# A change to a kernel

A Trainium2 kernel in raw Bass. Each change is traced through the code before it is run; then its result is given, and at the end why.

## The inputs

From the reference program:

~~~python
D_MODEL = 1024
BATCH = 1
SEQ = 512
DEPTH = 1
EPS = 1e-6
A_HEADS = 4
A_DK = 48
A_DV = 96
A_LOWRANK = 16
A_GATE_TAU = 16.0
A_CHUNK = 64
B_HEADS = 6
B_HEAD_DIM = 64
IDX_HEADS = 4
IDX_DIM = 32
B_TOPK_MAX = 256
B_QBLOCK = 32
C_HEADS = 6
C_HEAD_DIM = 64
C_PATTERNS = ((128, 1), (512, 4), (2048, 16))
C_QBLOCK = 128
D_WIDTH = 384
D_BLOCKS = 8
D_CONV = 4
D_C = 8.0
REL_BUCKETS = 32
REL_MAX_DIST = 2048
N_SOFTMAX_HEADS = B_HEADS + C_HEADS
N_BRANCH = 4
BRANCH_WIDTH = 384
MOE_GROUPS = 4
MOE_EXPERTS_PER_GROUP = 4
N_EXPERTS = MOE_GROUPS * MOE_EXPERTS_PER_GROUP
MOE_TOPK = 2
MOE_HIDDEN = 512
IN_SPLITS = (A_HEADS * A_DK, A_HEADS * A_DK, A_HEADS * A_DV, A_HEADS * A_DV, A_LOWRANK,
             B_HEADS * B_HEAD_DIM, B_HEADS * B_HEAD_DIM, B_HEADS * B_HEAD_DIM,
             IDX_HEADS * IDX_DIM, IDX_DIM, IDX_HEADS,
             C_HEADS * C_HEAD_DIM, C_HEADS * C_HEAD_DIM, C_HEADS * C_HEAD_DIM,
             D_WIDTH, D_WIDTH)
IN_TOTAL = sum(IN_SPLITS)
~~~

The reference program's inputs, by name, type and shape:

~~~text
x: float32 [1, 512, 1024]
w_in: float32 [1, 1024, 4404]
a_w2: float32 [1, 16, 192]
a_b2: float32 [1, 192]
a_gain: float32 [1, 384]
conv_w: float32 [1, 4, 384]
conv_b: float32 [1, 384]
lru_wr: float32 [1, 8, 48, 48]
lru_br: float32 [1, 384]
lru_wi: float32 [1, 8, 48, 48]
lru_bi: float32 [1, 384]
lru_lambda: float32 [1, 384]
w_gate: float32 [1, 4, 1024, 1024]
b_gate: float32 [1, 4, 1024]
w_branch: float32 [1, 4, 384, 1024]
w_out: float32 [1, 1024, 1024]
rel_bias: float32 [32, 12]
norm1: float32 [1, 1024]
norm2: float32 [1, 1024]
norm_f: float32 [1024]
moe_wrg: float32 [1, 1024, 4]
moe_brg: float32 [1, 4]
moe_wre: float32 [1, 1024, 16]
moe_bre: float32 [1, 16]
moe_wg: float32 [1, 16, 1024, 512]
moe_wu: float32 [1, 16, 1024, 512]
moe_wd: float32 [1, 16, 512, 1024]
~~~

## The kernel

This version passes the check below. Parts that the changes do not touch are left out, as marked.

~~~python
import math
from contextlib import ExitStack
import numpy as np
import concourse.bass as bass
from concourse import mybir
F32 = mybir.dt.float32
F16 = mybir.dt.float16
U32 = mybir.dt.uint32
I32 = mybir.dt.int32
ALU = mybir.AluOpType
ACT = mybir.ActivationFunctionType
AX = mybir.AxisListType
P = 128
T = 512
NT = T // P
D = 1024
KD = D // P
# ... lines 18 to 30 left out
GROUPS, EPG = 4, 4
NE = GROUPS * EPG
HID = 512
KH = HID // P
CAP = 96
# ... lines 36 to 38 left out
W16 = 1024.0
LAST = 2
# ... lines 41 to 47 stand in the diff
SKEW = 16
STEP = P // SKEW
# ... lines 50 to 62 left out
CHUNKS, CEND = [], {}
# ... lines 64 to 111 left out
STEPS = []
# ... lines 113 to 117 left out
ROUTED = NE - LAST
_at = STEPS.index(("u", ROUTED, 0))
STEPS[_at:_at + 4] = STEPS[_at + 2:_at + 4] + STEPS[_at:_at + 2]
CUT = STEPS.index(("d", NE - 1, 0))
def steps_to(kind, e):
    return STEPS.index((kind, e, 1)) + 1
def rel_bucket(dist):
    exact = BUCKETS // 2
    if dist < exact:
        return dist
# ... lines 128 to 134 stand in the diff
    sq[:, 0:P] = np.eye(P)
    r = np.arange(P)
    same = (r[:, None] // A_CHUNK) == (r[None, :] // A_CHUNK)
    sq[:, P:2 * P] = same & (r[None, :] >= r[:, None])
# ... lines 139 to 151 stand in the diff
    for j in range(n):
        dist = T - 1 - j
# ... lines 154 to 160 left out
    sel = np.zeros((2, 2 * HEADS), np.float32)
# ... lines 162 to 164 left out
def build(nc, d, out):
    ctx = ExitStack()
    with ctx:
        sems = {}
        def S(name):
            if name not in sems:
                sems[name] = ctx.enter_context(nc.semaphore(name))
            return sems[name]
        arena = ctx.enter_context(nc.sbuf_tensor("arena", [P, 49292], F32))
        def view(at, *shape):
            n = int(np.prod(shape))
            v = arena[:, at:at + n]
            if len(shape) == 2:
                v = v.rearrange("p (a b) -> p a b", b=shape[1])
            elif len(shape) == 3:
                v = v.rearrange("p (a b c) -> p a b c", b=shape[1], c=shape[2])
            return v
# ... lines 182 to 186 left out
        XS = 13312
        xs = view(XS, NT, D)
# ... lines 189 to 217 left out
        GR = 40076
# ... lines 219 to 233 left out
        hg = view(9216, NT, D)
# ... lines 235 to 245 left out
        EARLY, READY = 5, 10
        NS, NW = len(STAGE), len(SPLIT)
        SLOT = [*range(READY), *range(FIRST), READY, *range(FIRST, READY - 2), READY + 1]
        for _c in range(len(SLOT), len(STEPS)):
# ... lines 250 to 253 left out
            return max((i + 1 for i in range(c) if SLOT[i] == SLOT[c]), default=0)
        stage = [arena[:, STAGE[i]:STAGE[i] + CHUNK] for i in SLOT]
# ... lines 256 to 264 stand in the diff
        onehot_T = [arena[:, XS + 1536 + 256 * i:XS + 1536 + 256 * (i + 1)].bitcast(F16) for i in range(LAST)]
        yout = [arena[:, 9216 + D * i:9216 + D * (i + 1)] for i in range(2)]
        hgT = [[view(19456 + 512 * i + 256 * j, KH * CAP // 2).bitcast(F16) for j in range(2)] for i in range(2)]
        yg = [view(STAGE[SLOT[len(STEPS) - NS + t]], 2, D) for t in range(NT)]
        nf, nf_dense = arena[:, 48268:48268 + D], arena[:, 8192:8192 + D]
        y16 = [[arena[:, 9216 + D * i + 512 * j:9216 + D * i + 512 * (j + 1)].bitcast(F16) for j in range(2)] for i in range(2)]
        tok_iota = arena[:, 32768:32768 + T]
# ... lines 272 to 281 stand in the diff
        relb = sb("relb", [BUCKETS + 2, 2 * HEADS])
        NROW = 74
        rows = sb("rows", [NROW, P])
        cols = sb("cols", [P, NROW])
# ... lines 286 to 292 stand in the diff
        ones = sb("ones", [P, 1])
        eps = sb("eps", [P, 1])
        stat = sb("stat", [P, 4, NT])
        wa2 = sb("wa2", [A_RANK, 4 * 64])
        gain = sb("gain", [P, W])
        iw = sb("iw", [P, NT, IDX_HEADS])
        m8 = sb("m8", [P, 8])
        nmx = sb("nmx", [P, 4])
        lsum = sb("lsum", [P, 2, HEADS])
        rl = sb("rl", [P, 2, HEADS])
        ostat = sb("ostat", [P, NT * A_HEADS])
        wr = sb("wr", [P, KD, GROUPS + NE])
        rbias = sb("rbias", [P, GROUPS + NE])
        rt = sb("rt", [P, 16, NT, 4])
        gates = sb("gates", [P, NT, NE])
        rlog = sb("rlog", [P, NT, GROUPS + NE])
        beat = sb("beat", [P, 2, NT * (GROUPS + 1), EPG * EPG])
        beat_flat = beat[:, :, :, :].rearrange("p a b c -> p (a b c)")
# ... lines 311 to 322 stand in the diff
        sel16 = ctx.enter_context(nc.sbuf_tensor("sel16", [P, NT, NE], F16))
        selj = sb("selj", [P, 2, NT, NE])
        rank = ctx.enter_context(nc.sbuf_tensor("rank", [P, NT, NE], F16))
# ... lines 326 to 332 stand in the diff
        fits = ctx.enter_context(nc.sbuf_tensor("fits", [1, 1], I32))
        ps = [ctx.enter_context(nc.psum_tensor(f"bank{i}", [P, 512], F32)) for i in range(8)]
        main, aux, lgb = ps[0:2], ps[2:4], ps[4:6]
        oa_bank = ((ps[6], ps[7]), (ps[4], ps[5]))
# ... lines 337 to 352 stand in the diff
        def pad_columns(half_):
            return half_.rearrange("p (k a c) -> p k a c", a=2, c=64)
# ... lines 355 to 361 left out
        def split_views(c, halves):
            kind, _, _, width = CHUNKS[c]
# ... lines 364 to 378 left out
        def _(sp_):
            for t in range(NT):
                sp_.dma_start(xs[:, t, :], d["x"][0, t * P:(t + 1) * P, :]).then_inc(S(f"tokens_in{t}"), 16)
            def mixer_load(c):
                kind, name, col, width = CHUNKS[c]
                if c >= CS:
                    sp_.wait_ge(S("c_split"), c - CS + 1)
# ... lines 386 to 401 left out
            def stage_load(c):
                kind, e, hf = STEPS[c]
                k = 2 if kind == "d" else 4
                src = d["moe_w" + kind][0, e][k * P * hf:k * P * (hf + 1), :]
                src = src.rearrange("(k p) n -> p k n", k=k) if kind == "d" else src.rearrange("(p k) n -> p k n", k=k)
                sp_.dma_start(stage[c].rearrange("p (k n) -> p k n", k=k), src).then_inc(S(f"stage_landed{SLOT[c]}"), 16)
            for c in range(NC_):
                if c == CEND["early"] + 9:
                    sp_.wait_ge(S("o_done"), 2 * NT)
                    sp_.dma_start(hres, d["x"][0].rearrange("(t p) n -> p t n", p=P)).then_inc(S("xres_landed"), 16)
                    for e in range(EARLY):
                        stage_load(e)
                if CEND["cv"] + AHEAD <= c < CEND["cv"] + 2 * AHEAD:
                    i = c - CEND["cv"] - AHEAD
                    nothing = bass.AP(d["c_tab"].tensor, d["c_tab"].offset + (BUCKETS + 2) * (T + P), [(0, 2 * P), (1, D)])
                    sp_.dma_start(y_rows[2 * P * i:2 * P * (i + 1), :], nothing).then_inc(S(f"tokens_in{i}"), 16)
                mixer_load(c)
# ... lines 419 to 441 stand in the diff
                    sp_.wait_ge(S(f"y_stored{i}"), 16 * (ROUTED // 2))
                for t in range(NT):
                    sp_.wait_ge(S("split_done"), len(STEPS) - NS + t + 1)
# ... lines 445 to 455 stand in the diff
                        sp_.wait_ge(S("e_used"), e - 1)
                    s = e % 2
                    for w, name in ((wg, "moe_wg"), (wu, "moe_wu"), (wd, "moe_wd")):
                        sp_.dma_start(w[s], d[name][0, e].rearrange("(k p) n -> p k n", p=P)
                                      ).then_inc(S(f"e_landed{s}"), 16)
            for t in range(NT):
                sp_.wait_ge(S("y_done"), t + 1)
                sp_.dma_start(out[0, t * P:(t + 1) * P, :], onorm[:, t, :]).then_inc(S("stored"), 16)
            sp_.wait_ge(S("stored"), 16 * NT)
        @block.gpsimd
        def _(pool):
            pool.dma_start(cst[:, :], d["c_sq"][:, 0:NCST]).then_inc(S("cst_landed"), 16)
            pool.memset(rows[:, :], 0.0).then_inc(S("pool_step"), 1)
# ... lines 469 to 471 left out
            pool.dma_start(spread, d["c_sq"][:, NCST:]).then_inc(S("btab_landed"), 16)
            pool.memset(bd, 0.0).then_inc(S("pool_step"), 1)
            pool.memset(wa2[:, :], 0.0).then_inc(S("pool_step"), 1)
            pool.wait_ge(S("pool_step"), 3)
# ... lines 476 to 486 left out
            pool.dma_start(gain[:, :], d["a_gain"][0:1, :].to_broadcast([P, W])).then_inc(S("mixw_landed"), 16)
# ... lines 488 to 491 left out
            pool.dma_start(rbias[:, 0:GROUPS], d["moe_brg"][0:1, :].to_broadcast([P, GROUPS])).then_inc(S("wr_landed"), 16)
            pool.dma_start(rbias[:, GROUPS:], d["moe_bre"][0:1, :].to_broadcast([P, NE])).then_inc(S("wr_landed"), 16)
            pool.dma_start(cst16[:, :], d["c_half"]).then_inc(S("wr_landed"), 16)
# ... lines 495 to 499 left out
            for br in range(2):
                h0 = HEADS * (1 - br)
                for r in range(STEP):
                    toeplitz = bass.AP(scratch.tensor, scratch.offset + h0 * P * (T + P) + P - 1 - r,
                                       [(T + P - STEP, SKEW), (P * (T + P), HEADS), (1, T)])
                    pool.dma_start(bias[r:P:STEP, h0:h0 + HEADS, :], toeplitz).then_inc(S(f"bias_landed{br}"), 16)
            pool.wait_ge(S("o_done"), 2 * NT)
            pool.dma_start(gain2, d["norm2"][0:1, :].to_broadcast([P, D])).then_inc(S("gain2_landed"), 16)
# ... lines 508 to 518 stand in the diff
                        pool.dma_start(tok_iota, d["c_tab"][BUCKETS + 4:BUCKETS + 5, 0:T].to_broadcast([P, T])
# ... lines 520 to 534 stand in the diff
                        if e >= 2:
                            pool.wait_ge(S(f"y_stored{e % 2}"), 16 * (e // 2))
                        pool.indirect_dma_start(out=y_rows, out_offset=bass.IndirectOffsetOnAxis(ap=row_of[0:CAP, e:e + 1], axis=0),
# ... lines 538 to 544 stand in the diff
            def link(ins):
                state["step"] += 1
                ins.then_inc(S("act_step"), 1)
                act.wait_ge(S("act_step"), state["step"])
# ... lines 549 to 553 left out
            def csplit(c):
                kind, name, col, width = CHUNKS[c]
# ... lines 556 to 562 left out
            act.dma_start(n1rows[:, :], d["norm1"][0].rearrange("(a b) -> a b", b=P)).then_inc(S("n1_landed"), 16)
            act.wait_ge(S("memsets"), 4)
            link(act.activation(stat[:, 2, 0:1], ones[:, 0:1], ACT.Sqrt))
            def square(t):
                act.wait_ge(S(f"tokens_in{t}"), 16)
                act.activation(view(CVR + D * t, D), xs[:, t, :], ACT.Square,
                               accum_out=stat[:, 0, t:t + 1]).then_inc(S("ss_ready"), 1)
# ... lines 570 to 578 left out
            act.wait_ge(S("pool_step"), 1)
# ... lines 580 to 600 left out
            def tile_out(dst, scale=1.0, rows_=P, n=T):
# ... lines 602 to 605 left out
                kind = CHUNKS[c][0]
                drain_main(lambda b: act.activation(dst, b[0:rows_, 0:n] if kind != "R" else
# ... lines 608 to 656 left out
            for m, dst in ((0, tr), (1, ti)):
                for c in range(KW):
                    act.wait_ge(S("lru_full"), n + 1)
                    act.activation(dst[:, c, :], aux[n % 2][:, :], ACT.Tanh, scale=0.5,
                                   bias=half[:, 32 + 3 * m + c:33 + 3 * m + c]).then_inc(S("lru_tanh"), 1)
# ... lines 662 to 672 left out
            act.activation(sq_, sq_, ACT.Sqrt).then_inc(S("lru_sqrt"), 1)
# ... lines 674 to 676 left out
            act.activation(na, na, ACT.Ln, bias=ones[:, 0:1]).then_inc(S("gla_ln"), 1)
# ... lines 678 to 711 left out
            act.activation(ostat[:, :], ostat[:, :], ACT.Sqrt, scale=1.0 / A_DV, bias=eps[:, 0:1]).then_inc(S("oa_rms"), 1)
# ... lines 713 to 778 left out
            def split(c):
                act.wait_ge(S(f"stage_landed{SLOT[c]}"), landed(c))
                if c >= NW:
                    act.wait_ge(S("chunk_used"), c - NW + 1)
                act.activation(w_hi[c % NW], stage[c], ACT.Copy, scale=WSCALE).then_inc(S("hi_done"), 1)
            act.wait_ge(S("ml_done"), KD)
# ... lines 785 to 798 stand in the diff
                    act.wait_ge(S("c_split"), NC_)
                    for i in SPLIT_AT[m]:
                        split(i)
                drain_main(lambda b, m=m: act.activation(hgT_f[:, m % 2, :], b[:, :], ACT.Copy))
                if m <= KD - AHEAD and m in SPLIT_AT:
                    for i in SPLIT_AT[m]:
                        split(i)
# ... lines 806 to 813 stand in the diff
            act.activation(rt[:, 9, :, 0], rt[:, 8, :, 0], ACT.Exp).then_inc(S("rt_exp"), 1)
            def load_nf(to):
                act.dma_start(to, d["norm_f"].rearrange("(a n) -> a n", a=1).to_broadcast([P, D])).then_inc(S("nf_landed"), 16)
            def ending():
                def rms(t):
                    act.wait_ge(S("ss_ready"), NT // 2 + t + 1)
                    act.activation(stat[:, 2, t:t + 1], stat[:, 0, t:t + 1], ACT.Sqrt, scale=1.0 / D, bias=eps[:, 0:1]
                                   ).then_inc(S("rms_ready"), 1)
                for t in range(NT):
                    act.wait_ge(S("moe_done"), t + 1)
                    act.activation(onorm[:, t, :], hres[:, t, :], ACT.Square, accum_out=stat[:, 0, t:t + 1]).then_inc(S("ss_ready"), 1)
# ... lines 825 to 827 left out
            with act.If(fit):
                def x_hi(e):
                    for j in range(2):
                        act.wait_ge(S("xgT_full"), 2 * e + j + 1)
# ... lines 832 to 834 left out
                                       ACT.Copy).then_inc(S("xhi_done"), 1)
# ... lines 836 to 841 stand in the diff
                            act.wait_ge(S("h_ready"), e)
                        act.activation(sgr, ps[2 * (e % 2)][:, 0:KH * CAP], ACT.Tanh, scale=0.5 / WSCALE).then_inc(S("sg_ready"), 1)
                        if e == NE - 1:
                            link(act.activation(stat[:, 2, 0:1], ones[:, 0:1], ACT.Sqrt))
                    if x_at(c):
                        x_hi(x_at(c))
                    if STEPS[c - 1][0] == "u" and STEPS[c - 1][2] and STEPS[c - 1][1] < NE - 1:
                        eh = STEPS[c - 1][1]
# ... lines 850 to 853 left out
                    if kind == "d" and hf:
                        act.wait_ge(S("chunk_used"), steps_to("d", e))
                        if e >= 2:
                            act.wait_ge(S(f"y_stored{e % 2}"), 16 * min(e // 2, ROUTED // 2))
                        for j in range(2):
                            if e < ROUTED:
                                act.activation(yout[e % 2][0:CAP, 512 * j:512 * (j + 1)], ps[4 + j][0:CAP, :], ACT.Copy,
                                               scale=1.0 / (WSCALE * HSCALE)).then_inc(S("y_out"), 1)
                            else:
# ... lines 863 to 876 stand in the diff
                n = 0
# ... lines 878 to 886 left out
        def _(pe):
# ... lines 888 to 937 left out
            pe.transpose(ps[7][:, 3 * P:3 * P + KD], n1rows[:, :], ident[0:KD, 0:KD]).then_inc(S("small_T"), 1)
# ... lines 939 to 1167 left out
            for m in range(KD + 2):
                if m < KD:
# ... lines 1170 to 1172 left out
                    last.then_inc(S("out_full"), 1)
                if 1 <= m <= KD:
                    pe.wait_ge(S("hg_ready"), m)
                    b = main_bank()
                    for t in range(NT):
                        last = pe.transpose(b[:, t * P:(t + 1) * P], hg[:, t, (m - 1) * P:m * P], ident)
                    main_full(last)
                if m >= 2:
# ... lines 1181 to 1184 left out
                                         start=(k == 0 and t == 0), stop=(k == KD - 1), skip_group_check=True)
                    last.then_inc(S("hgT_used"), 1)
# ... lines 1187 to 1196 stand in the diff
                for t in range(NT):
                    last = pe.matmul(near_token(e), onehot_near[e][:, t, :], told[:, t, 0:1, e],
                                     start=(t == 0), stop=(t == NT - 1))
                last.then_inc(S("token_full"), 1)
            pe.wait_ge(S("path_known"), 1)
            fit = pe.value_load(fits[:, :], min_val=0, max_val=1)
            with pe.If(fit):
                def all_tokens():
# ... lines 1205 to 1222 stand in the diff
                    pe.matmul(ps[2][:, :], w_hi[0][:, 0:P], w_hi[0][:, 0:512], start=True, stop=True)
                x_transposes(0)
                for c, (kind, e, hf) in enumerate(STEPS):
                    if kind == "d" and not hf:
# ... lines 1227 to 1230 left out
                        if 1 <= e <= ROUTED:
                            pe.wait_ge(S("y_out"), 2 * e)
                        else:
                            pe.wait_ge(S("token_read"), NEAR + 1)
                    if kind == "g":
                        pe.wait_ge(S("xlo_done"), 2 * e + hf + 1)
                        if e >= 2 and not hf:
                            pe.wait_ge(S("h_ready"), e - 1)
                    if c >= CUT:
                        pe.wait_ge(S(f"stage_landed{SLOT[c]}"), landed(c))
# ... lines 1241 to 1248 left out
                    pe.wait_ge(S("split_done"), c + 1)
# ... lines 1250 to 1278 left out
                pe.wait_ge(S("onehot_ready"), NEAR + NT + 1 + LAST)
# ... lines 1280 to 1283 left out
                for t in range(NT):
                    if t == NT - 1:
# ... lines 1286 to 1292 stand in the diff
                        last = pe.transpose(b[:, t * P:(t + 1) * P], xs[:, t, c * P:(c + 1) * P], ident)
                    main_full(last)
                pe.wait_ge(S("main_empty"), MEND["x2T"])
                n = y = 0
                for e in range(NE):
# ... lines 1298 to 1310 left out
                    if e == 0:
                        pe.wait_ge(S("token_read"), NEAR)
# ... lines 1313 to 1323 left out
        def _(dve):
            state = {"chain": "dve_step", "step": 0, "sig": {}, "chunk": 0, "main_hi": 0, "bank": MEND["ag"]}
            def link(ins):
                state["step"] += 1
                ins.then_inc(S(state["chain"]), 1)
                dve.wait_ge(S(state["chain"]), state["step"])
            def new_chain(name, sig):
                state.update(chain=name, step=0, sig=dict(sig))
            def sig(name, ins):
                n = state["sig"][name] = state["sig"].get(name, 0) + 1
                ins.then_inc(S(name), 1)
                dve.wait_ge(S(name), n)
            def tell(name, ins):
                state["sig"][name] = state["sig"].get(name, 0) + 1
                ins.then_inc(S(name), 1)
            ts, tt, stt = dve.tensor_scalar, dve.tensor_tensor, dve.scalar_tensor_tensor
            def flat(v):
                s = v.shape
                if len(s) == 3:
                    return v.rearrange("p a b -> p (a b)")
                return v
            dve.memset(ones[:, :], 1.0).then_inc(S("memsets"), 1)
# ... lines 1346 to 1617 left out
            for n, (m, b_) in enumerate(TERMS):
# ... lines 1619 to 1635 left out
                if b_ == (2 if early else 0):
                    sig("merge_done", stt(merged[:, m, :], g_, 1.0, aux[n % 2][:, :], ALU.add, ALU.mult))
                else:
                    link(stt(gterm, g_, 1.0, aux[n % 2][:, :], ALU.add, ALU.mult))
                    sig("merge_done", tt(merged[:, m, :], merged[:, m, :], gterm, ALU.add))
                if early and b_ % 2:
                    advance(PAIR0[m, b_ - 1] + AHEAD + 1)
            merged_lo(KD - 1)
            dve.wait_ge(S("xres_landed"), 16)
            def split(c):
                dve.wait_ge(S("hi_done"), c + 1)
                tell("split_done", stt(w_lo[c % NW], stage[c], WSCALE, w_hi[c % NW], ALU.mult, ALU.subtract))
            dve.wait_ge(S("gain2_landed"), 32)
            for m in range(KD):
                advance(CEND["merge"] + m + AHEAD)
                for i in SPLIT_AT.get(m - 1, ()):
                    split(i)
                dve.wait_ge(S("out_full"), m + 1)
                h_ = hres[:, :, m * P:(m + 1) * P]
                sig("h_done", stt(h_, lgb[m % 2][:, :].rearrange("p (t c) -> p t c", c=P), 1.0 / WSCALE, h_, ALU.mult, ALU.add))
                tell("hg_ready", tt(hg[:, :, m * P:(m + 1) * P], h_,
                                   gain2[:, m * P:(m + 1) * P].unsqueeze(1).to_broadcast([P, NT, P]), ALU.mult))
            dve.wait_ge(S("ssq_ready"), NT * KD)
# ... lines 1659 to 1664 stand in the diff
            wide = [P, NT * (GROUPS + 1), EPG, EPG]
            other, own = v.unsqueeze(2).to_broadcast(wide), v.unsqueeze(3).to_broadcast(wide)
            ahead, lead = (beat[:, j, :, :].rearrange("p n (i j) -> p n i j", j=EPG) for j in range(2))
            link(tt(rlog[:, :, :], ps[6][:, 0:NT * nr].rearrange("p (t n) -> p t n", n=nr),
                    stat[:, 3, :].unsqueeze(2).to_broadcast([P, NT, nr]), ALU.mult))
            link(tt(rlog[:, :, :], rlog[:, :, :], rbias[:, :].unsqueeze(1).to_broadcast([P, NT, nr]), ALU.add))
# ... lines 1671 to 1680 stand in the diff
            def R1(i, j=0):
                return rt[:, i, :, j:j + 1]
# ... lines 1683 to 1706 stand in the diff
                link(dve.tensor_reduce(R1(11), R(2), axis=AX.X, op=ALU.add))
                link(dve.reciprocal(R1(11), R1(11)))
                link(ts(R1(12), R1(9), 1.0, None, ALU.add))
# ... lines 1710 to 1726 left out
            with dve.If(fit):
                new_chain("dve_step_body", before)
                def x_lo(e):
                    for j in range(2):
                        dve.wait_ge(S("xhi_done"), 2 * e + j + 1)
                        hi, lo = (v[:, 4 * j:4 * j + 4, :].rearrange("p a b -> p (a b)") for v in xgT[e % 2])
                        tell("xlo_done", tt(lo, ps[6 + j][:, 0:4 * CAP], hi, ALU.subtract))
# ... lines 1734 to 1746 left out
                def tell_lists():
                    weights()
                    link(dve.tensor_copy(told[:, :, 1, :], selj[:, 1, :, :]))
                    for j, w in enumerate((w1, w2)):
                        link(tt(selj[:, j, :, :], selj[:, j, :, :], w.to_broadcast([P, NT, NE]), ALU.mult))
                    link(tt(gates[:, :, :], selj[:, 0, :, :], selj[:, 1, :, :], ALU.add))
                    link(ts(gates[:, :, :], gates[:, :, :], W16, None, ALU.mult))
                    link(dve.tensor_copy(told[:, :, 2, :], gates[:, :, :]))
                    tell("onehot_ready", tt(told[:, :, 3, :], gates[:, :, :], told[:, :, 2, :], ALU.subtract))
                def all_slots():
                    dve.wait_ge(S("token_full"), NEAR + 1)
                    got = ps[4][0:CAP, 0:4 * NE].rearrange("p (e a) -> p a e", a=4)
                    link(dve.tensor_copy(slotw[0:CAP, :], got[:, 2, ROUTED:]))
# ... lines 1760 to 1774 stand in the diff
                        dve.wait_ge(S("chunk_used"), steps_to("u", e))
                        b0 = 2 * (e % 2)
                        link(stt(sgr, sgr, 1.0, ps[b0][:, 0:KH * CAP], ALU.add, ALU.mult))
                        tell("h_ready", stt(hid, sgr, 0.5 * HSCALE / WSCALE ** 2, ps[b0 + 1][:, 0:KH * CAP],
                                            ALU.mult, ALU.mult))
                    if STEPS[c - 1][0] == "u" and STEPS[c - 1][2] and STEPS[c - 1][1] < NE - 1:
# ... lines 1781 to 1794 stand in the diff
                def add_last(t):
# ... lines 1796 to 1829 left out
def kernel(**inputs):
# ... lines 1831 to 1840 left out
    d["x2_rows"] = nc.dram_tensor("x2_rows", (T, D), F32, kind="Internal").ap()
# ... lines 1842 to 1846 left out
~~~

## The check

Each version is built for the chip and then run in the instruction-level simulator with its race detector on. The run must end, and the outputs must be finite and agree with the reference within bounds. A version can fail by a data race, a semaphore race, a deadlock, NaN or inf, wrong values, a read of memory that it has not written, or a refusal by the build. The simulator fills memory that was never written with NaN and refuses most reads of bytes that still belong to an earlier tile. The race detector takes semaphore waits and drains, with what follows from them, as order. Queue order serves between TensorE's matmuls and transposes, except in the row-tile case below; on another engine it does not order a compute instruction's write after an earlier compute instruction's read, whatever the distance. It also counts as data races, when nothing orders them, two engines on one PSUM bank and 32-partition quadrant, reads included; two matmuls from different row tiles of one tiling mode into one bank and quadrant; and two Pool instructions in which different Q7 cores both read or both write the same 16 partitions, the cores being counted from each operand's start partition. A wait on an engine's compute instruction covers its earlier compute instructions. Most reads of SBUF or PSUM bytes last written under another tensor's name are refused, padding included.

## Change 1, to the kernel above

~~~diff
--- before.py
+++ after.py
@@ -41,7 +41,8 @@
 AHEAD = 4
 FIRST = 5
 LOOK = 5
-WARM = 12
+WARM = 6
+PRE = 1
 NEAR = 2
 SPLIT_AT = {1: (0,), 2: (1,), 3: (2,), 5: (3, 4)}
 NOWHERE = 2 * T
@@ -128,7 +129,7 @@
     big = exact + int(np.float32(np.log(np.float32(dist) / np.float32(exact)) / np.float32(math.log(MAX_DIST / exact))
                                  * np.float32(BUCKETS - exact)))
     return min(big, BUCKETS - 1)
-NCST = 3 * P + 20
+NCST = 3 * P + 40
 PACKED = {"pack": (("alr", A_RANK), ("iw", IDX_HEADS)), "ikpack": (("ik", IDX_DIM),)}
 def constants():
     sq = np.zeros((P, NCST + P), np.float32)
@@ -139,13 +140,15 @@
     sq[:, 2 * P:3 * P] = np.where(r[None, :] > r[:, None], BIG, 0.0)
     sq[:, 3 * P:3 * P + 4] = r[:, None] + P * np.arange(NT)[None, :]
     sq[:, 3 * P + 4:3 * P + 20] = np.where(np.tril(np.ones((EPG, EPG)), -1), 0.0, np.finfo(np.float32).tiny).reshape(-1)
+    sq[:, 3 * P + 20:3 * P + 40] = np.repeat([0.5, 1.5], [EPG, NE])
     for h in range(IDX_HEADS):
         for n in range(IDX_DIM):
             sq[n % 16 + 64 * (n // 16), NCST + IDX_DIM * h + n] = 1.0
-    half = np.zeros((P, 2 * P), np.float16)
-    half[:, 0:P] = r[:, None] < r[None, :]
+    half = np.zeros((P, 2 * P + CAP), np.float16)
+    half[:, 0:P] = (r[:, None] < r[None, :]) - float(NOWHERE) * np.eye(P)
     half[:, P:2 * P] = 1.0
-    numbers = np.repeat(np.arange(1, P + 1, dtype=np.float16), NE)[None, :]
+    half[:, 2 * P:] = np.arange(CAP) - NOWHERE
+    numbers = (np.repeat(np.arange(P), NE) - NOWHERE).astype(np.float16)[None, :]
     n = T + P
     tab = np.zeros((BUCKETS + 5, n), np.float32)
     tab[BUCKETS + 4, 0:T] = np.arange(T)
@@ -256,9 +259,9 @@
         w_hi = [arena[:, a:a + CHUNK // 2].bitcast(F16) for a, _ in SPLIT]
         w_lo = [arena[:, a:a + CHUNK // 2].bitcast(F16) for _, a in SPLIT]
         gain2 = arena[:, 48268:48268 + D]
-        onehot = view(9216, NT, CAP * (NE - NEAR) // 2).bitcast(F16).rearrange("p t (c e) -> p t c e", e=NE - NEAR)
+        onehot = view(9216, NT, P * NE // 2).bitcast(F16).rearrange("p t (c e) -> p t c e", e=NE)
         slots = view(19456, P * NE // 2).bitcast(F16).rearrange("p (c e) -> p c e", e=NE)
-        xg = arena[:, 8192:8192 + D]
+        xg = [arena[:, 8192:8192 + D], arena[:, 6144:6144 + D]]
         def token_half(v):
             return v.bitcast(F16).rearrange("p (k c) -> p k c", c=CAP)
         sgr, hid = view(XS + 768, KH * CAP), view(XS + 1152, KH * CAP)
@@ -272,10 +275,10 @@
         def sb(name, shape):
             return ctx.enter_context(nc.sbuf_tensor(name, shape, F32))
         cst = sb("cst", [P, NCST])
-        tokid, beaten_by = cst[:, 3 * P:3 * P + 4], cst[:, 3 * P + 4:3 * P + 20]
+        tokid, beaten_by, place_below = cst[:, 3 * P:3 * P + 4], cst[:, 3 * P + 4:3 * P + 20], cst[:, 3 * P + 20:3 * P + 40]
         spread = view(OT[3], P)
-        cst16 = ctx.enter_context(nc.sbuf_tensor("cst16", [P, 2 * P], F16))
-        earlier, allones = cst16[:, 0:P], cst16[:, P:2 * P]
+        cst16 = ctx.enter_context(nc.sbuf_tensor("cst16", [P, 2 * P + CAP], F16))
+        earlier, allones, places16 = cst16[:, 0:P], cst16[:, P:2 * P], cst16[:, 2 * P:]
         ident, glamask, future = cst[:, 0:P], cst[:, P:2 * P], cst[:, 2 * P:3 * P]
         btab = arena[0:BUCKETS + 2, CVR + 4608:CVR + 4608 + T + P]
         bias_rows = arena[0:2 * HEADS, CVR + 5248:CVR + 5248 + T + P]
@@ -286,7 +289,7 @@
         c_norm1, c_norm2, c_bgate = cols[:, 0:8], cols[:, 8:16], cols[:, 16:48]
         c_convw, c_convb, c_br, c_bi, c_lam, c_b2 = (cols[:, 48:60], cols[:, 60:63], cols[:, 63:66], cols[:, 66:69],
                                                      cols[:, 69:72], cols[:, 72:74])
-        n1rows = sb("n1rows", [KD, P])
+        n1rows = arena[0:KD, GR + 6144:GR + 6144 + P]
         n1cols = sb("n1cols", [P, KD])
         half = sb("half", [P, 38])
         sp = sb("sp", [P, 8, 3])
@@ -311,12 +314,18 @@
         xgT = [[token_half(view(XS + 384 * j, KD * CAP // 2)) for j in range(2)],
                [token_half(beat_flat[:, 0:KD * CAP // 2]), token_half(view(39436, KD * CAP // 2))]]
         onehot_near = [v.rearrange("p (t c) -> p t c", t=NT) for v in
-                       (beat_flat[:, KD * CAP // 2:(KD + NT) * CAP // 2].bitcast(F16), view(39820, NT * CAP // 2).bitcast(F16))]
+                       (beat_flat[:, KD * CAP // 2:KD * CAP // 2 + NT * P // 2].bitcast(F16), view(39820, NT * P // 2).bitcast(F16))]
         def x_at(c):
             kind, e, hf = STEPS[c]
-            if e + 1 < NE and hf and kind == ("u" if e < NEAR else "g"):
+            if c == 0:
+                return 1
+            if c == STEPS.index(("d", 0, 0)):
+                return 2
+            if NEAR <= e < NE - 1 and hf and kind == "g":
                 return e + 1
             return None
+        def x_gathered(e):
+            return xg[1] if e == 1 else xg[0]
         place = sb("place", [P, 3, NT, GROUPS + 1, EPG])
         etop = sb("etop", [P, 2, NT, NE])
         ssq = sb("ssq", [P, NT, KD])
@@ -326,7 +335,7 @@
         total = sb("total", [P, 2])
         wsel = sb("wsel", [P, 2, NT])
         told = ctx.enter_context(nc.sbuf_tensor("told", [P, NT, 4, NE], F16))
-        slotv = sb("slotv", [P, 3, NE])
+        slotv = sb("slotv", [P, 2, NE])
         slotw = sb("slotw", [P, LAST])
         row_of = ctx.enter_context(nc.sbuf_tensor("row_of", [P, NE], U32))
         token_of = ctx.enter_context(nc.sbuf_tensor("token_of", [P, NE], U32))
@@ -337,16 +346,16 @@
         sum_bank = ((ps[2], ps[3]), (ps[6], ps[7]), (ps[4], ps[5]), (ps[0], ps[1]))
         scratch, x2_rows, y_rows = d["bias_scratch"], d["x2_rows"], d["y_rows"]
         def near_token(e):
-            return ps[7][0:CAP, e:e + 1]
+            return ps[7][:, e:e + 1]
         def y_bank(e):
             return ps[0:2] if e == NE - 1 else ps[4:6]
         MIXW = 20 + 1 + 1
         block = ctx.enter_context(nc.Block())
         def onehot_views(t):
-            return (onehot[:, t, :, :], slots[:, 0:CAP, NEAR:], rank[:, t, NEAR:].unsqueeze(1).to_broadcast([P, CAP, NE - NEAR]))
+            return (onehot[:, t, 0:CAP, :], slots[:, 0:CAP, :], rank[:, t, :].unsqueeze(1).to_broadcast([P, CAP, NE]))
         def near_views(e):
-            return (onehot_near[e], slots[:, 0:CAP, e].unsqueeze(1).to_broadcast([P, NT, CAP]),
-                    rank[:, :, e].unsqueeze(2).to_broadcast([P, NT, CAP]))
+            return (onehot_near[e][:, :, 0:CAP], places16.unsqueeze(1).to_broadcast([P, NT, CAP]),
+                    ps[5][:, 0:NT * NE].rearrange("p (t e) -> p t e", e=NE)[:, :, e].unsqueeze(2).to_broadcast([P, NT, CAP]))
         def landed_count(c):
             return 16 * sum({"branch": 2, "pack": 3, "ikpack": 2}.get(CHUNKS[j][0], 1) for j in range(c % CS, c + 1, CS))
         PACK0 = KD * 2 * A_DK
@@ -419,23 +428,28 @@
             sp_.wait_ge(S("merge_done"), 4 * KD)
             for c in range(EARLY, READY - 2):
                 stage_load(c)
-            for c in range(READY, READY + FIRST - 1):
+            for c in range(READY, READY + FIRST):
                 sp_.wait_ge(S("split_done"), splits_ahead(c))
                 stage_load(c)
-            for t in range(NT):
-                sp_.wait_ge(S("x2_ready"), t + 1)
+            for t in (NT - 1, *range(NT - 1)):
+                if t == NT - 1:
+                    sp_.wait_ge(S("rstd2_ready"), 2)
+                else:
+                    sp_.wait_ge(S("x2_ready"), t + 1)
                 sp_.dma_start(x2_rows[t * P:(t + 1) * P, :], xs[:, t, :]).then_inc(S("x2_stored"), 16)
+            sp_.wait_ge(S("xg_landed"), 16)
+            stage_load(READY - 2)
             sp_.wait_ge(S("path_known"), 1)
             fit = sp_.value_load(fits[:, :], min_val=0, max_val=1)
             with sp_.If(fit):
-                sp_.wait_ge(S("xg_landed"), 16)
-                sp_.wait_ge(S("out_full"), KD)
-                for c in (READY - 2, READY - 1, *range(READY + FIRST - 1, len(STEPS))):
+                sp_.wait_ge(S("x2_stored"), 16 * NT)
+                stage_load(READY + FIRST)
+                sp_.wait_ge(S("xgT_full"), 4)
+                stage_load(READY - 1)
+                for c in range(READY + FIRST + 1, len(STEPS)):
                     if splits_ahead(c):
                         sp_.wait_ge(S("split_done"), splits_ahead(c))
-                    elif c == READY + FIRST:
-                        sp_.wait_ge(S("x2_stored"), 16 * NT)
-                    elif c > READY:
+                    else:
                         sp_.wait_ge(S("token_full"), NEAR + 1)
                     stage_load(c)
                 for i in range(2):
@@ -445,11 +459,9 @@
                     sp_.dma_start(yg[t], y_rows.rearrange("(j t p) n -> t p j n", j=2, p=P)[t]
                                   ).then_inc(S(f"tokens_in{t}"), 16)
             with sp_.Else():
-                for i in range(READY):
-                    if i < READY - 2:
-                        sp_.wait_ge(S(f"stage_landed{i}"), 32 if i < FIRST - 1 else 16)
-                sp_.wait_ge(S("out_full"), KD)
-                sp_.wait_ge(S("split_done"), FIRST)
+                for i in range(READY - 1):
+                    sp_.wait_ge(S(f"stage_landed{i}"), 32 if i < FIRST else 16)
+                sp_.wait_ge(S("split_done"), FIRST + PRE)
                 sp_.wait_ge(S("token_full"), NEAR)
                 for e in range(NE):
                     if e >= 2:
@@ -508,11 +520,22 @@
             pool.wait_ge(S("merge_done"), NBR * EARLY_M)
             pool.dma_start(slots.rearrange("p c e -> p (c e)"), d["c_slots"].to_broadcast([P, P * NE])).then_inc(S("gain2_landed"), 16)
             pool.wait_ge(S("out_full"), KD)
-            pool.memset(xg, 0.0).then_inc(S("xg_clear"), 1)
+            for v in xg:
+                pool.memset(v, 0.0).then_inc(S("pool_step"), 1)
+            pool.wait_ge(S("pool_step"), 5)
+            def gather_rows(e):
+                pool.indirect_dma_start(out=x_gathered(e)[0:CAP, :], out_offset=None, in_=x2_rows,
+                                        in_offset=bass.IndirectOffsetOnAxis(ap=token_of[0:CAP, e:e + 1], axis=0),
+                                        bounds_check=T - 1, oob_is_err=False).then_inc(S("xg1_landed" if e == 1 else "xg_landed"), 16)
+            pool.wait_ge(S("token_read"), 1)
+            pool.wait_ge(S("x2_stored"), 16 * NT)
+            gather_rows(0)
+            pool.wait_ge(S("token_read"), 2)
+            gather_rows(1)
             pool.wait_ge(S("path_known"), 1)
             fit = pool.value_load(fits[:, :], min_val=0, max_val=1)
             with pool.If(fit):
-                for n in range(ROUTED + 3):
+                for n in range(NEAR, ROUTED + 3):
                     if n == 4:
                         for t in range(NT):
                             pool.wait_ge(S(f"tokens_in{t}"), 32)
@@ -520,15 +543,10 @@
                                        ).then_inc(S("gain2_landed"), 16)
                     if n < NE:
                         e = n
-                        if e == 0:
-                            pool.wait_ge(S("xg_clear"), 1)
-                            pool.wait_ge(S("x2_stored"), 16 * NT)
-                        else:
-                            pool.wait_ge(S("xgT_full"), 2 * e)
-                        pool.wait_ge(S("token_read"), min(e, NEAR) + 1)
-                        pool.indirect_dma_start(out=xg[0:CAP, :], out_offset=None, in_=x2_rows,
-                                                in_offset=bass.IndirectOffsetOnAxis(ap=token_of[0:CAP, e:e + 1], axis=0),
-                                                bounds_check=T - 1, oob_is_err=False).then_inc(S("xg_landed"), 16)
+                        pool.wait_ge(S("xgT_full"), 2 * e)
+                        if e == NEAR:
+                            pool.wait_ge(S("token_read"), NEAR + 1)
+                        gather_rows(e)
                     if n >= 3:
                         e = n - 3
                         pool.wait_ge(S("y_out"), 2 * (e + 1))
@@ -538,7 +556,7 @@
                                                 in_=yout[e % 2][0:CAP, :], in_offset=None, bounds_check=2 * T - 1, oob_is_err=False
                                                 ).then_inc(S(f"y_stored{e % 2}"), 16)
             with pool.Else():
-                pool.wait_ge(S("x2_stored"), 16 * NT)
+                pool.wait_ge(S("xg_landed"), 16)
         @block.scalar
         def _(act):
             state = {"main": 0, "step": 0, "chunk": 0}
@@ -785,14 +803,14 @@
             for m in range(KD):
                 if CEND["merge"] + AHEAD + m < NC_:
                     csplit(CEND["merge"] + AHEAD + m)
-                if m == KD - 1:
-                    link(act.activation(stat[:, 2, 0:1], ones[:, 0:1], ACT.Sqrt))
                 act.wait_ge(S("h_done"), m + 1)
                 if m:
                     act.wait_ge(S("ssq_ready"), NT * m)
                 for t in range(NT):
                     act.activation(sq_dump[:, t, :], hres[:, t, m * P:(m + 1) * P], ACT.Square, accum_out=ssq[:, t, m:m + 1]
                                    ).then_inc(S("ssq_ready"), 1)
+                if m == KD - 2:
+                    link(act.activation(stat[:, 2, 0:1], ones[:, 0:1], ACT.Sqrt))
                 if m >= 2:
                     act.wait_ge(S("hgT_used"), m - 1)
                 if m > KD - AHEAD and m in SPLIT_AT:
@@ -806,8 +824,11 @@
             act.wait_ge(S("ms_ready"), 1)
             act.activation(stat[:, 2, :], stat[:, 0, :], ACT.Sqrt, scale=1.0 / D, bias=eps[:, 0:1]).then_inc(S("rms_ready"), 1)
             act.wait_ge(S("rstd2_ready"), 1)
-            for t in range(NT):
+            for t in range(NT - 1):
                 act.activation(xs[:, t, :], hg[:, t, :], ACT.Copy, scale=stat[:, 3, t:t + 1]).then_inc(S("x2_ready"), 1)
+            act.wait_ge(S("hgT_used"), KD)
+            for i in range(FIRST, FIRST + PRE):
+                split(i)
             act.wait_ge(S("rt_sub"), 1)
             act.activation(rt[:, 2, :, :], rt[:, 1, :, :], ACT.Exp).then_inc(S("rt_exp"), 1)
             act.wait_ge(S("rt_diff"), 1)
@@ -836,6 +857,8 @@
                 x_hi(0)
                 act.wait_ge(S("hgT_used"), KD)
                 for c, (kind, e, hf) in enumerate(STEPS):
+                    if FIRST + PRE <= c + LOOK < CUT:
+                        split(c + LOOK)
                     if kind == "g" and hf:
                         act.wait_ge(S("chunk_used"), steps_to("g", e))
                         if e >= 1:
@@ -863,14 +886,13 @@
                                 act.wait_ge(S("token_read"), NEAR + 1)
                                 act.activation(y16[e % 2][0][0:CAP, 512 * j:512 * (j + 1)], y_bank(e)[j][0:CAP, :], ACT.Copy,
                                                scale=slotw[0:CAP, e - ROUTED:e - ROUTED + 1]).then_inc(S("y_out"), 1)
-                    if FIRST <= c + LOOK < CUT:
-                        split(c + LOOK)
                     if c == len(STEPS) // 2:
                         load_nf(nf)
                 ending()
             with act.Else():
-                act.wait_ge(S("xg_clear"), 1)
-                act.wait_ge(S("onehot_ready"), NEAR + NT)
+                act.wait_ge(S("xg_landed"), 16)
+                act.wait_ge(S("xg1_landed"), 16)
+                act.wait_ge(S("onehot_ready"), NEAR)
                 load_nf(nf_dense)
                 for c in range(KD):
                     drain_main(lambda b, c=c: act.activation(xnT[:, c, :], b[:, :], ACT.Copy))
@@ -1187,10 +1209,11 @@
             pe.wait_ge(S("sel_ready"), 1)
             for t in range(NT):
                 for t2 in range(t + 1):
-                    pe.matmul(ps[5][:, t * NE:(t + 1) * NE], earlier if t2 == t else allones, sel16[:, t2, :],
-                              start=(t2 == 0), stop=(t2 == t))
+                    last = pe.matmul(ps[5][:, t * NE:(t + 1) * NE], earlier if t2 == t else allones, sel16[:, t2, :],
+                                     start=(t2 == 0), stop=(t2 == t))
+            last.then_inc(S("rank_full"), 1)
             for t in range(NT):
-                last = pe.matmul(ps[5][:, NT * NE:(NT + 1) * NE], allones, sel16[:, t, :], start=(t == 0), stop=(t == NT - 1))
+                last = pe.matmul(ps[6][:, 0:NE], allones, sel16[:, t, :], start=(t == 0), stop=(t == NT - 1))
             last.then_inc(S("rank_full"), 1)
             for e in range(NEAR):
                 pe.wait_ge(S("onehot_ready"), e + 1)
@@ -1205,18 +1228,21 @@
                     pe.wait_ge(S("onehot_ready"), NEAR + NT + 1)
                     for e in range(NE):
                         for t in range(NT):
-                            last = pe.matmul(ps[4][0:CAP, 4 * e:4 * e + 4], onehot_near[e][:, t, :] if e < NEAR else onehot[:, t, :, e - NEAR],
+                            last = pe.matmul(ps[4][:, 4 * e:4 * e + 4], onehot[:, t, :, e],
                                              told[:, t, :, e], start=(t == 0), stop=(t == NT - 1))
                     last.then_inc(S("token_full"), 1)
                 def x_transposes(e):
-                    pe.wait_ge(S("xg_landed"), 16 * (e + 1))
+                    if e == 1:
+                        pe.wait_ge(S("xg1_landed"), 16)
+                    else:
+                        pe.wait_ge(S("xg_landed"), 16 * max(e, 1))
                     if e == 0:
                         pe.wait_ge(S("token_read"), NEAR)
                     else:
                         pe.wait_ge(S("xlo_done"), 2 * e)
                     for j in range(2):
                         for k in range(4):
-                            last = pe.transpose(ps[6 + j][:, k * CAP:(k + 1) * CAP], xg[0:CAP, 4 * P * j + k:4 * P * (j + 1):4],
+                            last = pe.transpose(ps[6 + j][:, k * CAP:(k + 1) * CAP], x_gathered(e)[0:CAP, 4 * P * j + k:4 * P * (j + 1):4],
                                                 ident[0:CAP, 0:CAP])
                         last.then_inc(S("xgT_full"), 1)
                 for _ in range(WARM):
@@ -1286,7 +1312,8 @@
                         put_back(t, 0)
                     put_back(t, 1).then_inc(S("sum_full"), 1)
             with pe.Else():
-                pe.wait_ge(S("x2_ready"), NT)
+                pe.wait_ge(S("x2_ready"), NT - 1)
+                pe.wait_ge(S("rstd2_ready"), 2)
                 for c in range(KD):
                     b = main_bank()
                     for t in range(NT):
@@ -1659,6 +1686,7 @@
             sig("ms_ready", dve.tensor_reduce(stat[:, 0, :], ssq[:, :, :], axis=AX.X, op=ALU.add))
             dve.wait_ge(S("rms_ready"), 3)
             sig("rstd2_ready", dve.reciprocal(stat[:, 3, :], stat[:, 2, :]))
+            tell("rstd2_ready", ts(xs[:, NT - 1, :], hg[:, NT - 1, :], stat[:, 3, NT - 1:NT], None, ALU.mult))
             dve.wait_ge(S("hgT_used"), KD)
             nr = GROUPS + NE
             v = rlog[:, :, :].rearrange("p t (g e) -> p (t g) e", e=EPG)
@@ -1671,10 +1699,10 @@
             link(tt(lead, other, own, ALU.subtract))
             link(tt(ahead, lead, beaten_by.rearrange("p (i j) -> p i j", j=EPG).unsqueeze(1).to_broadcast(wide), ALU.is_ge))
             link(dve.tensor_reduce(place[:, 0, :, :, :].rearrange("p t g e -> p (t g) e"), ahead, axis=AX.X, op=ALU.add))
-            link(ts(place[:, 1, :, :, :], place[:, 0, :, :, :], 0.5, None, ALU.is_lt))
-            link(ts(place[:, 2, :, :, :], place[:, 0, :, :, :], 1.5, None, ALU.is_lt))
+            link(tt(place[:, 1, :, :, :].rearrange("p t g e -> p t (g e)"), place[:, 0, :, :, :].rearrange("p t g e -> p t (g e)"),
+                    place_below.unsqueeze(1).to_broadcast([P, NT, GROUPS + NE]), ALU.is_lt))
             group = place[:, 1, :, 0, :].unsqueeze(3).to_broadcast([P, NT, GROUPS, EPG])
-            sig("sel_ready", tt(sel16[:, :, :].rearrange("p t (g e) -> p t g e", e=EPG), place[:, 2, :, 1:, :], group, ALU.mult))
+            sig("sel_ready", tt(sel16[:, :, :].rearrange("p t (g e) -> p t g e", e=EPG), place[:, 1, :, 1:, :], group, ALU.mult))
             gl, elog = rlog[:, :, 0:GROUPS], rlog[:, :, GROUPS:]
             def R(i):
                 return rt[:, i, :, :]
@@ -1683,24 +1711,26 @@
             link(dve.tensor_reduce(R1(0), gl, axis=AX.X, op=ALU.max))
             sig("rt_sub", tt(R(1), gl, R1(0).to_broadcast([P, NT, GROUPS]), ALU.subtract))
             dve.wait_ge(S("rank_full"), 1)
-            link(stt(flat(rank[:, :, :]), ps[5][:, 0:NT * NE], 1.0, flat(sel16[:, :, :]), ALU.add, ALU.mult))
             sig("onehot_ready", tt(*near_views(0), ALU.is_equal))
-            link(dve.tensor_reduce(total[:, 0:1], ps[5][:, NT * NE:(NT + 1) * NE], axis=AX.X, op=ALU.max))
+            dve.wait_ge(S("rank_full"), 2)
+            link(dve.tensor_reduce(total[:, 0:1], ps[6][:, 0:NE], axis=AX.X, op=ALU.max))
             sig("path_known", ts(fits[:, :], total[0:1, 0:1], float(CAP), None, ALU.is_le))
             for e in range(NEAR):
                 dve.wait_ge(S("token_full"), e + 1)
-                sig("token_read", ts(token_of[0:CAP, e:e + 1], near_token(e), float(NOWHERE), None, ALU.add))
+                sig("token_read", ts(token_of[0:CAP, e:e + 1], near_token(e)[0:CAP, :], float(NOWHERE), None, ALU.add))
                 if e + 1 < NEAR:
-                    tell("onehot_ready", tt(*near_views(e + 1), ALU.is_equal))
-            link(tt(selj[:, 0, :, :].rearrange("p t (g e) -> p t g e", e=EPG), place[:, 1, :, 1:, :], group, ALU.mult))
+                    sig("onehot_ready", tt(*near_views(e + 1), ALU.is_equal))
+            for i in range(FIRST, FIRST + PRE):
+                split(i)
+            link(dve.tensor_copy(flat(rank[:, :, :]), ps[5][:, 0:NT * NE]))
+            link(ts(place[:, 2, :, :, :], place[:, 0, :, :, :], 0.5, None, ALU.is_lt))
+            link(tt(selj[:, 0, :, :].rearrange("p t (g e) -> p t g e", e=EPG), place[:, 2, :, 1:, :], group, ALU.mult))
             link(tt(selj[:, 1, :, :], sel16[:, :, :], selj[:, 0, :, :], ALU.subtract))
             for j in range(2):
                 link(tt(etop[:, j, :, :], elog, selj[:, j, :, :], ALU.mult))
                 link(dve.tensor_reduce(R1(7, j), etop[:, j, :, :], axis=AX.X, op=ALU.add))
             sig("rt_diff", tt(R1(8), R1(7, 1), R1(7, 0), ALU.subtract))
-            dve.wait_ge(S("x2_ready"), NT)
-            for t in range(NT):
-                tell("onehot_ready", tt(*onehot_views(t), ALU.is_equal))
+            dve.wait_ge(S("x2_ready"), NT - 1)
             w1, w2 = wsel[:, 0, :].unsqueeze(2), wsel[:, 1, :].unsqueeze(2)
             def weights():
                 dve.wait_ge(S("rt_exp"), 2)
@@ -1760,15 +1790,23 @@
                     link(tt(slotw[0:CAP, :], slotw[0:CAP, :], got[:, 3, ROUTED:], ALU.add))
                     link(ts(slotw[0:CAP, :], slotw[0:CAP, :], 1.0 / (HSCALE * W16), None, ALU.mult))
                     link(ts(slotw[0:CAP, 0:LAST - 1], slotw[0:CAP, 0:LAST - 1], 1.0 / WSCALE, None, ALU.mult))
-                    link(ts(slotv[0:CAP, 1, :], got[:, 0, :], float(NOWHERE), None, ALU.add))
-                    link(dve.tensor_copy(token_of[0:CAP, NEAR:], slotv[0:CAP, 1, NEAR:]))
-                    link(stt(slotv[0:CAP, 2, :], got[:, 1, :], float(T), slotv[0:CAP, 1, :], ALU.mult, ALU.add))
-                    sig("token_read", dve.tensor_copy(row_of[0:CAP, :], slotv[0:CAP, 2, :]))
+                    link(ts(slotv[0:CAP, 0, :], got[:, 0, :], float(NOWHERE), None, ALU.add))
+                    link(dve.tensor_copy(token_of[0:CAP, NEAR:], slotv[0:CAP, 0, NEAR:]))
+                    link(stt(slotv[0:CAP, 1, :], got[:, 1, :], float(T), slotv[0:CAP, 0, :], ALU.mult, ALU.add))
+                    sig("token_read", dve.tensor_copy(row_of[0:CAP, :], slotv[0:CAP, 1, :]))
                 x_lo(0)
                 for c, (kind, e, hf) in enumerate(STEPS):
-                    if c == 4:
+                    if c == 0:
+                        for t in range(NT):
+                            tell("onehot_ready", tt(*onehot_views(t), ALU.is_equal))
+                        x_lo(1)
+                    if c == 3:
                         all_slots()
-                    if x_at(c):
+                    if FIRST + PRE <= c + LOOK < CUT:
+                        split(c + LOOK)
+                    if c == 1:
+                        tell_lists()
+                    if c and x_at(c):
                         x_lo(x_at(c))
                     if kind == "u" and hf:
                         dve.wait_ge(S("sg_ready"), e + 1)
@@ -1781,14 +1819,10 @@
                         h_lo(STEPS[c - 1][1])
                     if kind == "d" and hf and e >= ROUTED:
                         y_lo(e)
-                    if FIRST <= c + LOOK < CUT:
-                        split(c + LOOK)
-                    if c == 1:
-                        tell_lists()
                     if c == 4 * NE // 2:
                         dve.wait_ge(S("gain2_landed"), 48)
                         for i in range(LAST):
-                            tell("onehot_ready", ts(onehot_T[i][0:CAP, :], tok_iota[0:CAP, :], slotv[0:CAP, 1, ROUTED + i:ROUTED + i + 1], None, ALU.is_equal))
+                            tell("onehot_ready", ts(onehot_T[i][0:CAP, :], tok_iota[0:CAP, :], slotv[0:CAP, 0, ROUTED + i:ROUTED + i + 1], None, ALU.is_equal))
                     if c >= len(STEPS) - NT:
                         for t in ((0,), (), (1,), (2, 3))[c - len(STEPS) + NT]:
                             add_rows(t)
~~~

### Trace

1. The diff in order.
 - WARM 12→6, PRE=1, NCST +20. `c_sq` gains 20 thresholds. `earlier` gains -1024 on its diagonal. `places16` and `numbers` become index-1024.
 - `onehot` is now [NT, P, NE] at 9216. `xg` becomes two buffers (8192, 6144). `n1rows` moves to arena GR+6144.
 - `onehot_near` is widened to P columns. `x_at` is changed. `slotv` has two planes. `near_token` covers 128 rows. The views still write 0:CAP.
 - SP: x2 store order, stage loads 8, 9, 14 and 15, Else counts.
 - Pool: two memsets, gathers 0 and 1 before the branch, `xg1_landed`.
 - ACT: Sqrt preload moved, three x2 tiles, split(5) early, splits at loop top, Else waits.
 - PE: two `rank_full` increments, total in ps[6], 128-wide one-hot matmuls, x waits.
 - DVE: x2 tile 3, `place_below`, near views from ps[5], split(5), one-hots moved into the body, `all_slots` at c=3.

2. Constants. `sq` has NCST+P columns, and 3P+20..3P+40 takes 4 values of 0.5 and 16 of 1.5, so `place_below` is [P,20]. It broadcasts over NT against `place` viewed as [P,4,20]. Group planes get <0.5 and experts get <1.5, as before. `place[:,2]` is recomputed with 0.5 before `selj`. The arithmetic agrees.

3. Ranks. A selected token gets (earlier count)-1024. An unselected one gets a count of at least 0. `places16` runs -1024..-929 and `numbers` -1024..-897, all exact in F16. No unselected token can match. Ranks from 96 up reach at most -513 and match nothing in 0:CAP. The values hold.

4. x2. DVE's `ts(xs[:, NT - 1, :], hg...)` follows `sig("rstd2_ready", ...)`, which waits on its scalar. It also follows `rms_ready` 3, which covers ACT. SP waits `rstd2_ready` 2 for tile 3 and `x2_ready` 1..3 for the others. Could the one-hots overwrite hg while it is being read? ACT's reads are covered by `x2_ready` NT-1, and DVE's own read by its later `sig` and `link` waits. Closed.

5. Gathers. Pool's memsets bring `pool_step` from 3 to 5, which it waits for. Gather 0 waits `token_read` 1 and `x2_stored` 64, and gather 1 waits `token_read` 2. PE waits 16 on `xg_landed` for e=0, 16 on `xg1_landed` for e=1, and 16*2=32 for e=2. Gather 2 rewrites xg[0] only after `xgT_full` 4, so no two gathers in flight share `xg_landed`. For e=15, PE waits 240, which is 15 gathers on that semaphore. The counts agree.

6. Stage loads. c=14 uses slot 4 and needs 5 splits, made at m=5. c=16 uses slot 5 and needs 6, made by PRE. c=9 waits `xgT_full` 4. Slot 8's load waits `xg_landed` 16, which implies `out_full` KD through Pool. Else counts: slots 0..4 get 32 and 5..8 get 16, matching the loads. ACT's early split(5) waits `chunk_used` only if NW is 5 or less; the SPLIT list is left out.

7. PSUM. ps[6] held router logits; DVE reads them into `rlog` before `sel_ready`, which PE waits for before writing the total there. DVE reads ps[5] after `rank_full` 1 while PE may write ps[6], another bank. It reads ps[6] after `rank_full` 2. ps[7] near e=1 waits `onehot_ready` 2, given after token 0 was read. `tt` with places16 in SBUF and ps[5] has only one PSUM input, which the Trainium skill allows on VectorE. No collision.

8. Body start. DVE at c=0 makes four one-hots and x_lo(1); at c=1, split(6) and `tell_lists`, so `onehot_ready` reaches 2+4+1=7. At c=3 `all_slots` waits `token_full` 3. By then split_done is 8, and PE needs 4 for steps 0..3. PE's `token_read` 3 wait for e=0 stands at c=4, so the all_tokens call lies no later. x_hi(2) at c=4 waits `xgT_full` 5; PE's transposes follow step 3's reads of xgT[0]. Where PE places them within step 4 is left out. No cycle shows in the printed lines.

9. The widened one-hots. `near_views` writes `onehot_near[e][:, :, 0:CAP]`, but PE's stationary operand is `onehot_near[e][:, t, :]`, 128 columns. What do columns 96..127 hold? For e=0 the view is beat_flat[384:640]. Each t spans 64 words, of which 48 are written; words 48..63 keep what `beat` held. Plane 1 of beat is floats 320..639, so these words are still `lead`, fp32 logit differences. Nothing printed clears them. They are written bytes under the same tensor, so this is not an unwritten read.

10. Read as F16, each such word gives two halves. The low half is mantissa bits; exponent field 31 comes up about once in 32. There are 4*16=64 words on 128 partitions, 8192 words, so about 250 halves read as Inf or NaN, fewer for zero differences. The matmul with `told` therefore writes non-finite sums into ps[7] rows 96..127 of the first near token.

11. Does that reach a result? DVE reads `near_token(e)[0:CAP, :]`, and a stationary column affects only its own output row. So rows 0..95 stay right and `token_of` is right. The non-finite values exist on the way, in PSUM, but no printed line reads them.

12. The same holds for `onehot[:, t, :, e]`. The written part is words 0..767 of each 1024; the last 256 are old hg values, whose low halves also read as NaN in places. ps[4] rows 96..127 get them, and `got` takes 0:CAP only. For e=1 the pad lies in 39820..40076; its earlier writer is in lines left out, so an unwritten read there stays open.

13. Weighing. Ranks, gathers, banks and counters close on printed waits. The new access that does not close cleanly is the 32 padding columns: old fp32 bits enter TensorE as F16, and non-finite PSUM values follow on practically any data. If values on the way must be finite, the near matmul for e=0 fails first. If only consumed values matter, the `[0:CAP]` slices shield the output and the version passes. The forecast is a non-finite value on the way, with a pass nearly as likely.

Verdict before the run: it produces NaN or inf (chance of passing: 44 in 100).

### Result

The version produced NaN or inf.

~~~text
NonfiniteError: beat has 44 nan elements, 0.2685546875%
~~~

## Trying a fix

Steps 9, 10 and 12 found it. The 44 nan elements are 0.2685546875% of 16384, exactly one 128 by 128 F16 operand `onehot_near[0][:, t, :]` in `beat`. The refusal comes at that operand. Columns 96 to 127 of both one-hot kinds need finite values.

~~~diff
--- before.py
+++ after.py
@@ -145,8 +145,8 @@
         for n in range(IDX_DIM):
             sq[n % 16 + 64 * (n // 16), NCST + IDX_DIM * h + n] = 1.0
-    half = np.zeros((P, 2 * P + CAP), np.float16)
+    half = np.zeros((P, 3 * P), np.float16)
     half[:, 0:P] = (r[:, None] < r[None, :]) - float(NOWHERE) * np.eye(P)
     half[:, P:2 * P] = 1.0
-    half[:, 2 * P:] = np.arange(CAP) - NOWHERE
+    half[:, 2 * P:] = np.arange(P) - NOWHERE
     numbers = (np.repeat(np.arange(P), NE) - NOWHERE).astype(np.float16)[None, :]
     n = T + P
@@ -278,5 +278,5 @@
         tokid, beaten_by, place_below = cst[:, 3 * P:3 * P + 4], cst[:, 3 * P + 4:3 * P + 20], cst[:, 3 * P + 20:3 * P + 40]
         spread = view(OT[3], P)
-        cst16 = ctx.enter_context(nc.sbuf_tensor("cst16", [P, 2 * P + CAP], F16))
+        cst16 = ctx.enter_context(nc.sbuf_tensor("cst16", [P, 3 * P], F16))
         earlier, allones, places16 = cst16[:, 0:P], cst16[:, P:2 * P], cst16[:, 2 * P:]
         ident, glamask, future = cst[:, 0:P], cst[:, P:2 * P], cst[:, 2 * P:3 * P]
@@ -355,6 +355,6 @@
             return (onehot[:, t, 0:CAP, :], slots[:, 0:CAP, :], rank[:, t, :].unsqueeze(1).to_broadcast([P, CAP, NE]))
         def near_views(e):
-            return (onehot_near[e][:, :, 0:CAP], places16.unsqueeze(1).to_broadcast([P, NT, CAP]),
-                    ps[5][:, 0:NT * NE].rearrange("p (t e) -> p t e", e=NE)[:, :, e].unsqueeze(2).to_broadcast([P, NT, CAP]))
+            return (onehot_near[e], places16.unsqueeze(1).to_broadcast([P, NT, P]),
+                    ps[5][:, 0:NT * NE].rearrange("p (t e) -> p t e", e=NE)[:, :, e].unsqueeze(2).to_broadcast([P, NT, P]))
         def landed_count(c):
             return 16 * sum({"branch": 2, "pack": 3, "ikpack": 2}.get(CHUNKS[j][0], 1) for j in range(c % CS, c + 1, CS))
@@ -1798,4 +1798,5 @@
                 for c, (kind, e, hf) in enumerate(STEPS):
                     if c == 0:
+                        dve.memset(onehot[:, :, CAP:P, :], 0.0)
                         for t in range(NT):
                             tell("onehot_ready", tt(*onehot_views(t), ALU.is_equal))
~~~

The near comparisons now write all 128 columns, and the memset clears the other padding before the `onehot_ready` counts that PE waits for. Rows 0 to 95 keep their sums. `cst16` grows by 64 bytes per partition, less than moving `n1rows` freed. Risks are an unseen user of words 40060 to 40076, and a left-out order or second fault that the early stop hid. These leave a pass likelier than not. Chance of passing: 77 in 100.

The patched version passed the check.

The pass confirms that finite padding in the one-hots ends the refusal; the patched version was not run on a chip. It cures the fault that the check reports: every one-hot column that PE loads now gets a finite value before the load, and the 128-wide operands stay. Rows 0 to 95, the only rows that DVE reads, get the same sums with and without the patch. What it gives up is small: wider comparisons, a larger `cst16`, and one more memset in DVE's queue. A memset of the `onehot_near` padding was another way. No run tested the `onehot` hunk alone, so its need is unproven.

## Why change 1 failed

The rule, that a non-finite operand read fails, comes from the message. Before the change the stationary operand was 96 columns wide, all written, which protected these lines. On a chip the values that the kernel uses would likely be right even without the patch (not run): by `lhsT.T @ rhs`, as the Trainium skill's page on TensorE gives it, a stationary column feeds only its own output row, and DVE reads `[0:CAP, :]`.

The trace in hindsight. The forecast was right, by the real cause; steps 9 and 10 decided it and hold. Step 8's c=4 for the first `d` step is not supported: the order of `STEPS` is left out, and the printed swap at `STEPS.index(("u", ROUTED, 0))` would put expert ROUTED's `d` before its `u` if `d` followed `u` directly.

The result settles step 13's doubt: an operand is checked as it is read, since the message names `beat` in SBUF rather than a PSUM bank. Step 11's point that no printed line reads rows 96..127 still bears on the chip. Step 12's second place, the `onehot` padding, is cleared in the patched version, though no run shows it failing alone. Its doubt on the old contents at 39820 for e = 1 stays open, because the patched comparisons write that padding before PE reads it. Steps 6 and 8 rested partly on left-out lines (SPLIT, the order of STEPS, PE's call of the transposes); the pass of the patched version, which keeps those parts, bears out their result in this check.

To carry over. When a matmul's stationary operand is widened beyond the columns that are written, find what bits the padding holds under the operand's dtype: stale fp32 words read as F16 can give NaN, and this check refuses the operand even if the affected output rows go unread.
